# A change to a kernel

A Trainium2 kernel in raw Bass. Each change is traced through the code before it is run; then its result is given, and at the end why.

## The inputs

From the reference program:

~~~python
D_MODEL = 2048
BATCH = 1
SEQ = 256
DEPTH = 1
GMLP_WIDTH = 1024
GMLP_GROUPS = 8
GMLP_GROUP_DIM = GMLP_WIDTH // GMLP_GROUPS
CHUNK = 128
ATTN_HEADS = 8
HEAD_DIM = 128
ATTN_WIDTH = ATTN_HEADS * HEAD_DIM
Q_LORA_RANK = 512
IDX_HEADS = 16
IDX_HEAD_DIM = 64
IDX_ROPE_DIM = 32
INDEX_TOPK = 256
QUERY_BLOCK = 128
ROPE_THETA = 10000.0
FFN_HIDDEN = -(-8 * D_MODEL // (3 * 256)) * 256
N_MOD = 6
NORM_EPS = 1e-6
COL_UV = 0
COL_QLAT = COL_UV + 2 * GMLP_WIDTH
COL_K = COL_QLAT + Q_LORA_RANK
COL_V = COL_K + ATTN_WIDTH
COL_KIDX = COL_V + ATTN_WIDTH
COL_IDXW = COL_KIDX + IDX_HEAD_DIM
COL_GATE = COL_IDXW + IDX_HEADS
IN_COLS = COL_GATE + 2 * D_MODEL
DEPTH_2 = 2
N_A_LAYERS = DEPTH_2 // 2
N_B_LAYERS = DEPTH_2 - N_A_LAYERS
RMS_EPS = 1e-6
E_A = D_MODEL
POOL_WINDOWS = (2, 4, 8, 16)
N_POOL_GROUPS = len(POOL_WINDOWS)
POOL_GROUP_DIM = E_A // N_POOL_GROUPS
HEADS_PER_GROUP = D_MODEL // HEAD_DIM
DILATED_PAIRS = ((128, 1), (512, 4), (2048, 16))
NEG_INF = -1e30
def setup_inputs(seed=0):
    out = dict(first_inputs(seed))
    for name, value in second_inputs(seed + 1).items():
        if name != "x":
            out[name + "_2"] = value
    return out
def setup_inputs(seed=0):
    import zlib
    import numpy as np
    out = dict(_drawn_inputs(seed))
    spreads = {}
    factors = {'gmlp_ln_b': 8.0, 'kidx_ln_b': 5.438, 'norm_kv_2': 3.58, 'norm_b_2': 3.432}
    for name, (base, spread) in spreads.items():
        noise = np.random.default_rng([zlib.crc32(name.encode()), seed]).standard_normal(out[name].shape)
        drawn = base * np.exp(spread * noise) if base else spread * noise
        out[name] = __import__('jax').numpy.asarray(drawn.astype(out[name].dtype))
    for name, factor in factors.items():
        out[name] = (out[name] * factor).astype(out[name].dtype)
    return out
~~~

## The kernel

This version passes the check below. Parts that the changes do not touch are left out, as marked.

~~~python
from contextlib import ExitStack, contextmanager
import numpy as np
import concourse.bass as bass
from concourse import mybir
F32 = mybir.dt.float32
F32R = mybir.dt.float32r
BF16 = mybir.dt.bfloat16
ALU = mybir.AluOpType
ACT = mybir.ActivationFunctionType
AX_X = mybir.AxisListType.X
P = 128
TT = 2
T = TT * P
# ... lines 14 to 21 left out
IH, IDIM, IROPE = 16, 64, 32
# ... lines 23 to 31 left out
IDX_SCALE = IH ** -0.5 * IDIM ** -0.5
# ... lines 33 to 86 left out
TAKES = [unit + (3 if i // 2 == 5 else 5) for i, unit in enumerate(LATE_SUMS)]
# ... lines 88 to 112 left out
    def at(self, name, div=1):
# ... lines 114 to 137 left out
def two_blocks(nc, x_in, fm_in, row_in, table_in, mask1_in, mask2_in, pool_in, ws_in, kidx_in,
               wa, wb, wc, out):
    with ExitStack() as ctx:
# ... lines 141 to 185 left out
        KB = 1024
# ... lines 187 to 190 left out
        qidxT = sb("qidxT", [P, IH // 2, T], at=free + 24 * KB)
# ... lines 192 to 198 left out
        kT2 = sb("kT2", [P, 2, T], at=sg_at + 4 * KB)
        kn = sb("kn", [P, TT, IDIM], at=sg_at + 6 * KB)
        kr = sb("kr", [P, TT, IROPE], at=sg_at + 6 * KB + 512)
        kidx_gb = sb("kidx_gb", [P, 2, IDIM], at=sg_at + 6 * KB + 768)
# ... lines 203 to 211 left out
        rl = sb("rl", [P, 2, 512])
# ... lines 213 to 234 left out
        start_raw = [sb(f"start_raw{i}", [P, UNIT], at=at) for i, at in enumerate(
            (q_at, q_at + 4 * KB, free + 24 * KB, free + 28 * KB, free, free + 4 * KB))]
        late_raw = [sb(f"late_raw{i}", [P, UNIT], at=at) for i, at in enumerate(
# ... lines 238 to 253 left out
        sums = [u[:].rearrange("p a (b t) -> p (a b) t", b=2), tok[:, 0].rearrange("p a (b t) -> p (a b) t", b=2)]
# ... lines 255 to 262 left out
        qT2 = [[sb(f"qT2_{i}_{g}", [P, Q_HEADS, T], at=h_at + at * KB) for g, at in enumerate(ats)]
               for i, ats in enumerate(((0, 4, 16), (8, 24, 28)))]
# ... lines 265 to 273 left out
        tb = ctx.enter_context(nc.psum_tensor("tb", [P, 4, N], F32))
# ... lines 275 to 367 left out
        idx_ready = sem("idx_ready")
        relu_ready = sem("relu_ready")
# ... lines 370 to 399 left out
        def cols(start, n):
            return bass.ds(start, n) if not isinstance(start, int) else slice(start, start + n)
# ... lines 402 to 430 left out
        def _(sp):
# ... lines 432 to 483 left out
            for tt in range(TT):
                for i, q in enumerate((3, 2)):
# ... lines 486 to 489 left out
        def _(pool):
            pool.memset(ones[:], 1.0).then_inc(memory_set, 1)
            pool.wait_ge(row_loaded, 4 * 16)
            pool.memset(kT2[:], 0.0).then_inc(memory_set, 1)
# ... lines 494 to 496 left out
            for tt in range(TT):
                ins = pool.tensor_scalar(kn[:, tt, :], kx[:, tt, 0:IDIM], mv[:, tt, 0:1], rstd[:, tt:tt + 1],
                                         ALU.subtract, ALU.mult)
            ins.then_inc(kn_step, 1)
            both = lambda i: kidx_gb[:, i:i + 1, :].to_broadcast([P, TT, IDIM])
# ... lines 502 to 510 left out
            pool.tensor_copy(kd[:, :, IROPE:IDIM], kn[:, :, IROPE:IDIM])
# ... lines 512 to 514 left out
            pool.tensor_scalar(kx[:, :, IDIM:], kx[:, :, IDIM:], IDX_SCALE, None, ALU.mult)
            pool.wait_ge(kn_step, 5)
            pool.tensor_copy(kd[:, :, IDIM:], kd[:, :, 0:IDIM]).then_inc(kidx_ready, 1)
# ... lines 518 to 523 left out
            for n in range(3):
                for tt in range(TT):
                    pool.wait_ge(y_hi, TT * n + tt + 1)
                    at = slice(tt * P, (tt + 1) * P)
# ... lines 528 to 532 left out
            for n in range(3):
# ... lines 534 to 538 left out
                for tt in range(TT):
                    pool.wait_ge(merged_hi, TT * n + tt + 1)
                    at = slice(tt * P, (tt + 1) * P)
# ... lines 542 to 607 left out
        def _(act):
# ... lines 609 to 661 left out
            def chunk(i):
                return slice(i * N, (i + 1) * N)
# ... lines 664 to 672 left out
            def square_x():
                for i in range(2):
                    n = slice(i * D // 2, (i + 1) * D // 2)
# ... lines 676 to 702 left out
                for k in range(4 * q, 4 * q + 4):
                    ins = scaled_in(k, xnT)
                ins.then_inc(in_scaled, 1)
                act.wait_ge(in_scaled, q)
                act.activation(Hh[:, 4 * q:4 * q + 4, :], xnT[:, 4 * q:4 * q + 4, :], ACT.Copy).then_inc(in_hi, 1)
            act.dma_start(ident[:], table_in[:, 0:P]).then_inc(ident_loaded, 16)
            act.wait_ge(memory_set, 1)
            load_root()
            for tt in range(TT):
                act.wait_ge(x_tile[tt], 16)
                ins = act.activation(xn[:, tt, :], x[:, tt, :], ACT.Square, accum_out=ssq[:, tt:tt + 1])
            ins.then_inc(ssq_ready, 1)
            root()
            act.wait_ge(rstd_ready, 1)
            for n in (slice(0, D // 2), slice(D // 2, D)):
                for tt in range(TT):
                    act.activation(xn[:, tt, n], x[:, tt, n], ACT.Copy, scale=rstd[:, tt:tt + 1]).then_inc(start_normed, 1)
            for k in range(KD // 2):
                act.wait_ge(tr_copy, c.up("copy"))
                act.activation(xnT[:, 2 * k:2 * k + 2, :], tb[:, k % 3, :].rearrange("p (k t) -> p k t", k=2), ACT.Copy)\
                    .then_inc(tb_free[k % 3], 1)
            for b in range(3):
                act.wait_ge(tb_free[b], 1 + len(range(b, KD // 2, 3)))
            scale_first()
            c.up("unit", FIRST_UNITS)
            c.up("raw", FIRST_UNITS)
            split_to(RING)
            scale_second()
            at = P
            for dst, n in ((ropeC, TT * HD), (ropeS, TT * HD), (iropeC, TT * IROPE), (iropeS, TT * IROPE)):
                act.dma_start(dst[:], table_in[:, at:at + n].rearrange("p (a b) -> p a b", a=TT)).then_inc(const_in, 16)
                at += n
            act.dma_start(mask1[:], mask1_in).then_inc(const_in, 16)
            for part in range(PARTS):
                split_to(2 * part + 7)
                if part == PARTS - 2:
                    split_to(PHASE + 1)
                    scale_in(1)
                put_by(part)
            split_to(2 * PHASE - 1)
            scale_in(2)
            split_to(3 * PHASE - 1)
            scale_in(3)
            split_to(KIDX3)
            act.wait_ge(in_split, QUARTERS + 1)
            act.dma_start(wsT[:], ws_in).then_inc(row_loaded, 16)
            act.dma_start(kidx_gb[:], kidx_in).then_inc(row_loaded, 16)
            for i, row in enumerate((ln_g, ln_b)):
                act.dma_start(row[:], row_in[i].partition_broadcast(P)).then_inc(row_loaded, 16)
            split_to(V3)
            finished(KIDX3 - 1)
            for tt in range(TT):
                ins = act.activation(junk[:, tt, :], tb[:, tt, :], ACT.Square, accum_out=ssq[:, tt:tt + 1])
            ins.then_inc(ssq_ready, 1)
            root()
            split_to(V3 + 1)
            finished(KIDX3)
            act.activation(kxT[0:80, :], tb[0:80, 2, 0:T], ACT.Copy).then_inc(tb_free[2], 1)
            split_to(K3B)
            act.wait_ge(tr_copy, c.up("copy"))
            act.activation(kx[:], tb[:, 2, 0:TT * 80].rearrange("p (t n) -> p t n", t=TT), ACT.Copy).then_inc(tb_free[2], 1)
            split_to(K3B + 1)
            take_hi_tile(qlath, 0, lambda j: vec("qlat_g", j))
            split_to(QI3 + 1)
            root()
            copy_tile(kT, 0)
            split_to(QI3B + 2)
            copy_tile(kT, 4)
            def gelu(part):
                act.wait_ge(uv_summed, part - 3)
                for tt in range(TT):
                    ins = act.activation(part_at(part, tt), part_at(part, tt), ACT.Gelu_apprx_tanh)
                ins.then_inc(z_ready, 1)
            split_to(UV3B + 1)
            gelu(4)
            split_to(Q3)
            act.wait_ge(memory_set, 2)
            act.wait_ge(tr_copy, c.up("copy"))
            act.activation(kT2[0:64, 0, :], tb[0:64, 2, 0:T], ACT.Copy)
            act.activation(kT2[64:128, 1, :], tb[64:128, 2, 0:T], ACT.Copy).then_inc(tb_free[2], 1)
            copy_tile(qidxT, 0)
            for i in range(IH):
                split_to(LOGITS0 + 4 + i)
                act.wait_ge(idx_ready, i + 1)
                if i >= 2:
                    act.wait_ge(relu_read, i - 1)
                w = P if i % 2 == 0 else T
                act.activation(rl[:, i % 2, 0:2 * w], tb[:, 2 + i % 2, 0:2 * w], ACT.Relu).then_inc(relu_ready, 1)
                if i == 1:
                    gelu(5)
                if i == 2:
                    copy_tile(qidxT, 4)
                if i == 5:
                    gelu(6)
                if i == 6:
                    copy_tile(qT, 0)
                if i == 9:
                    gelu(7)
                if i == 10:
                    copy_tile(qT, 4)
                if i == 12:
                    root()
            for upto in range(GATES0 + 10, MERGE0 + 6):
                split_to(upto)
                n, since = divmod(upto - GATES0 - 11, 8)
                exp_of, since_exp = divmod(upto - HEAD_AT[0] - 5, 4)
                turn_of, since_turn = divmod(upto - HEAD_AT[0] - 7, 4)
                if since_exp == 0 and 0 <= exp_of < HEADS1:
                    for tt, at in ((0, slice(T, T + P)), (1, slice(0, T))):
                        act.wait_ge(att_ready, c.up("att"))
                        ins = act.activation(att1[:, at], att1[:, at], ACT.Exp, bias=nmax[:, tt:tt + 1],
                                             accum_out=esum[:, tt:tt + 1])
                    ins.then_inc(exp_ready, 1)
                if since_turn == 0 and 0 <= turn_of < HEADS1:
                    act.wait_ge(tr_copy, c.up("copy"))
                    act.activation(pt1[:], tb[:, 1, 0:384], ACT.Copy).then_inc(tb_free[1], 1)
                n_y, between = divmod(upto - TURN0 - 4, 2)
                if between == 0 and 0 <= n_y < 3:
                    finished(GATES0 + 57 + 2 * n_y)
                    act.wait_ge(y_moved, MOVED * (n_y + 1))
                    for tt in range(TT):
                        act.activation(Hh[:, 4 * n_y:4 * n_y + 4, tt * P:(tt + 1) * P].rearrange("p k (i t) -> p k i t", i=4),
                                       y_half(n_y, tt), ACT.Copy).then_inc(y_hi, 1)
                if upto >= MERGE0 + 4:
                    act.wait_ge(tr_split, c.up("split"))
                    take_hi(Hh, 12 + 2 * (upto - MERGE0 - 4), upto % 2)
                if since == 0 and n >= 0:
                    finished(GATES0 + 8 * n + 7)
                    read_out(lambda tt: sg[:, tt, n * N:(n + 1) * N], n % 2, ACT.Sigmoid)
            for j in range(3):
                if j == 1:
                    split_to(MERGE0 + 25)
                    store_gate(0)
                split_to(MERGED_TAKEN_AT[j])
                act.wait_ge(merged_moved, MOVED * (j + 1))
                for tt in range(TT):
                    act.activation(mergedh[:, 4 * j:4 * j + 4, tt * P:(tt + 1) * P].rearrange("p k (i t) -> p k i t", i=4), merged_half(j % 2, tt),
                                   ACT.Copy).then_inc(merged_hi, 1)
            split_to(MERGE0 + 38)
            take_hi_tile(mergedh, 12)
            load_gate(gm1, 0)
            def square_mix(i, tt):
                act.wait_ge(mix_ready, TT * i + tt + 1)
                act.activation(junk[:, tt, :], mix[:, tt, chunk(i)], ACT.Square, scale=D ** -0.5, accum_out=mixsq[:, tt, i:i + 1])\
                    .then_inc(mix_squared, 1)
            for t in range(3):
                split_to(OUT0 + 8 * t + 11)
                square_tile(t % 2, t)
                if t == 0:
                    load_root()
                split_to(OUT0 + 8 * t + 13)
                for tt in range(TT):
                    square_mix(t, tt)
                if t == 1:
                    split_to(OUT0 + 25)
                    act.wait_ge(mod_used, START_USED + RING_LATE)
                    act.dma_start(x[:], x_in).then_inc(x_loaded, 16)
            split_to(FFN0)
            base = c.up("base")
            def square_out(tt):
                act.activation(junk[:, tt, :], acc[:, 2 + tt, :], ACT.Square, accum_out=ssqp[:, tt, 3:4]).then_inc(half_squared, 1)
                c.up("squared")
                half_root(tt, base)
            def sum_root(tt):
                act.wait_ge(poly_ready, tt + 1)
                act.activation(std[:, tt:tt + 1], poly[:, tt:tt + 1], ACT.Sqrt, bias=x_mean[:, tt:tt + 1]).then_inc(half_std, 1)
            act.wait_ge(half_done, c.up("half"))
            def scaled_x(kt, src, at):
                act.activation(xq[:, kt, at], src, ACT.Identity, scale=fA[:, kt:kt + 1],
                               bias=modfm[:, SHIFT_F + kt:SHIFT_F + kt + 1]).then_inc(xq_ready, 1)
                c.up("xq")
            def scaled_quad(tt, i, js):
                b = 2 * tt + i
                act.wait_ge(quad_turned, b + 1)
                for j in js:
                    scaled_x(4 * i + j, tb[:, b, j * P:(j + 1) * P], slice(tt * P, (tt + 1) * P))
# ... lines 879 to 881 left out
            def round_quad(tt, i):
                act.wait_ge(xq_ready, 4 * (2 * tt + i + 1))
                at = slice(tt * P, (tt + 1) * P)
# ... lines 885 to 888 left out
            def take_scaled(k):
                act.wait_ge(tr_split, c.up("split"))
                b = (k + 1) % 4
                for j in range(2):
                    scaled_x(2 * k + j, tb[:, b, j * T:(j + 1) * T], slice(0, T))
# ... lines 894 to 974 left out
            def square_half(i, tt):
                n = slice(i * D // 2, (i + 1) * D // 2)
# ... lines 977 to 1072 left out
            def token_order(dst, src, done):
                for tt in range(TT):
                    at = slice(tt * P, (tt + 1) * P)
# ... lines 1076 to 1092 left out
            def exponents(head):
                split_to(SCORES_AT[head] + 5)
                for tt, at in ((1, slice(0, NG * T)), (0, slice(NG * T, NG * (T + P)))):
# ... lines 1096 to 1186 left out
        def _(dve):
# ... lines 1188 to 1262 left out
            def chunk(i):
                return slice(i * N, (i + 1) * N)
            def sum_squares(parts=4):
                chain(dve.tensor_reduce(ssq[:], ssqp[:, :, 0:parts], AX_X, ALU.add))
            def layer_norm_stats(src, chunks):
                for tt in range(TT):
                    for i, chunk in enumerate(chunks):
# ... lines 1270 to 1314 left out
            def take_lo_tile(dst, src_hi, k, gain=None, banks=(0, 1)):
                for i, b in enumerate(banks):
                    dve.wait_ge(tr_hi, c.up("hi"))
                    take_lo(dst, src_hi, k + 2 * i, b, gain and (lambda j, i=i: gain(2 * i + j)))
            def masked_scores(att, parts, tokens):
# ... lines 1320 to 1325 left out
                for i, (tt, at) in enumerate(tokens):
# ... lines 1327 to 1458 left out
            layer_norm_stats(lambda tt, _: kx[:, tt, 0:IDIM], (0,))
# ... lines 1460 to 1467 left out
            def turn_query(t):
# ... lines 1469 to 1473 left out
                if t < 2:
                    rotate(0, tile, 8, IDIM, IROPE // 2, iropeC, iropeS)
# ... lines 1476 to 1486 left out
            keys = (slice(T, T + P), slice(0, T))
            dve.wait_ge(kidx_ready, 1)
            for i in range(IH):
# ... lines 1490 to 1496 left out
                dve.wait_ge(relu_ready, i + 1)
                weight = lambda j: kx[:, tt, IDIM + h + j:IDIM + h + j + 1]
                if h == 0:
                    ins = dve.tensor_scalar(score[:, keys[tt]], rl[:, tt, 0:w], weight(0), None, ALU.mult)
                else:
                    ins = dve.scalar_tensor_tensor(score[:, keys[tt]], rl[:, tt, 0:w], weight(0), score[:, keys[tt]],
                                                   ALU.mult, ALU.add)
                chain(ins)
                dve.scalar_tensor_tensor(score[:, keys[tt]], rl[:, tt, w:2 * w], weight(1), score[:, keys[tt]],
# ... lines 1506 to 1529 left out
            diagonal = (slice(T, T + P), slice(P, T))
# ... lines 1531 to 1629 left out
            def add_normed(src):
                sum_squares()
                rms(D)
                for n in (slice(0, D // 2), slice(D // 2, D)):
# ... lines 1634 to 1653 left out
            base_of(slice(0, TT))
# ... lines 1655 to 1703 left out
            split_x(0, 4, slice(P, T))
            split_first(1)
            split_x(4, 4, slice(P, T))
# ... lines 1707 to 1709 left out
            for k in range(4, KD // 2):
                split_x(2 * k, 2, slice(0, T))
                split(1)
            for i in range(2):
                split_x(4 * i, 4, slice(0, P))
            def hidden_lo(n, taken):
                for tt in range(TT):
                    dve.wait_ge(hid_hi, taken + tt + 1)
                    at = slice(tt * P, (tt + 1) * P)
# ... lines 1719 to 1746 left out
            base_of(slice(0, TT))
# ... lines 1748 to 1765 left out
            add_to(1, slice(0, 2 * P))
            add_to(1, slice(2 * P, N))
# ... lines 1768 to 1785 left out
            def remainder_slice(dst, rounded, k, blocks, j, gain):
                for tt in range(TT):
                    at = slice(tt * P, (tt + 1) * P)
# ... lines 1789 to 1916 left out
            def softmax(head, between=None):
# ... lines 1918 to 1922 left out
                masked_scores(att2, (
# ... lines 1924 to 1927 left out
                    ((1, slice(0, S1)), (0, slice(S1, S1 + NG * P))))
# ... lines 1929 to 1972 left out
            def gated_lo(i):
                split_to(GATE_TAKEN_AT[i] + 1)
                for tt in range(TT):
                    dve.wait_ge(gate_hi, TT * i + tt + 1)
                    at = slice(tt * P, (tt + 1) * P)
# ... lines 1978 to 2016 left out
            for i in range(3):
                split(8)
                tile_done()
                n = slice(i * N, (i + 1) * N)
# ... lines 2021 to 2029 left out
            base_of(slice(0, TT))
            n = slice(3 * N, D)
# ... lines 2032 to 2043 left out
        def _(pe):
# ... lines 2045 to 2052 left out
            def products(dst, h, l, k, s, kts, n, first, last, remainder, between=None):
                for i in range(kts):
                    if i == 1 and between:
                        between()
                    for tt in range(TT):
                        a, b = h[:, k + i, tt * P:(tt + 1) * P], l[:, k + i, tt * P:(tt + 1) * P]
                        w = slice(i * n, (i + 1) * n)
# ... lines 2060 to 2062 left out
                for i in range(kts):
                    for tt in range(TT):
                        w = slice(i * n, (i + 1) * n)
# ... lines 2066 to 2090 left out
            def tile_by_halves(h, l, pair, units, near_end=None):
# ... lines 2092 to 2098 left out
                for tt in range(TT):
                    for i, s, split in held:
                        if tt == 0:
                            pe.wait_ge(unit_split, split)
                        for j in range(2):
# ... lines 2104 to 2106 left out
                            w = slice(j * N, (j + 1) * N)
# ... lines 2108 to 2140 left out
            def late_sum(block):
                if block == 0:
                    pe.wait_ge(relu_ready, IH)
# ... lines 2144 to 2166 left out
            def sum_rows(m):
                half, s = m // HALF_TILES, m % START_SLOTS
                pe.wait_ge(start_loaded[s], 16 * (m // START_SLOTS + 1))
                for i, j in enumerate(half_columns(half)):
# ... lines 2171 to 2175 left out
            def sum_half(half):
                pe.wait_ge(mod_used, start_used((half + 1) * HALF_TILES))
                for i, j in enumerate(half_columns(half)):
# ... lines 2179 to 2191 left out
                transpose_pair(lambda tt, j: xn[:, tt, (2 * k + j) * P:(2 * k + j + 1) * P], k % 3, tr_copy)
            def latent_unit(q, i):
                unit(lambda tt: tb[:, tt, :], Hh, Hl, 4 * q + 2 * i, 2, N, q == i == 0, q == QUARTERS - 1 and i == 1)
            def latent(q):
                for i in range(2):
                    latent_unit(q, i)
            def index_unit(q):
                s, u = c.slot("unit", RING), c.n.get("unit", 0)
                c.up("raw", 1 + MODS.get(u, 0))
                c.up("unit")
                pe.wait_ge(unit_split, c.at("raw"))
                for i in range(4):
                    w, k = slice(i * 80, (i + 1) * 80), 4 * q + i
                    last = q == QUARTERS - 1 and i == 3
                    pe.matmul(tb[0:80, 2, 0:T], hi[:, s, w], Hh[:, k, :], start=q == i == 0, stop=False)
                    pe.matmul(tb[0:80, 2, 0:T], lo[:, s, w], Hh[:, k, :], start=False, stop=False)
                    mm = pe.matmul(tb[0:80, 2, 0:T], hi[:, s, w], Hl[:, k, :], start=False, stop=last)
                mm.then_inc(unit_used, 1)
            def part_tile(q, pair, before={}, after={}):
                dst = open_tile(pair)
                for i in range(2):
                    if i in before:
                        before[i]()
                    unit(dst, Hh, Hl, 4 * q + 2 * i, 2, N, i == 0, i == 1)
                    if i in after:
                        after[i]()
            turn_ident(7)
            for b in range(3):
                fill(b)
            pe.wait_ge(mod_based, 1)
            sum_half(0)
            turn_ident(3)
            pe.wait_ge(mod_taken, 1)
            sum_rows(8)
            def unsplit_unit(dst):
                s = c.slot("unit", RING)
                c.up("raw")
                c.up("unit")
                pe.wait_ge(raw_loaded[s], 16)
                for k in range(2):
                    pe.wait_ge(start_scaled, k + 1)
                    for tt in range(TT):
                        mm = pe.matmul(dst(tt), xnT[:, k, tt * P:(tt + 1) * P], raw[:, s, k * N:(k + 1) * N], start=k == 0, stop=False)
                mm.then_inc(unit_used, 1)
            first_parts = [open_tile(0), open_tile(1)]
            for dst in (lambda tt: tb[:, tt, :], *first_parts):
                unsplit_unit(dst)
            pe.wait_ge(mod_based, 2)
            sum_half(1)
            for _ in range(20):
                pe.transpose(tb[:, 2, 0:P], ident[:], ident[:])
            pe.wait_ge(in_split, 2)
            latent_unit(0, 1)
            for dst in first_parts:
                unit(dst, Hh, Hl, 2, 2, N, False, True)
            for part in range(2, PARTS):
                part_tile(0, part % 2, before={0: lambda: start_sum(1)} if part == PARTS - 1 else {})
            index_unit(0)
            for q in range(1, QUARTERS - 1):
                pe.wait_ge(in_split, q + 2)
                latent(q)
                for part in range(PARTS):
                    part_tile(q, part % 2, before={1: lambda: start_sum(q + 1)} if part == 6 else {})
                index_unit(q)
            def index_weights():
                fill(2)
                for tt in range(TT):
                    ins = pe.transpose(tb[:, 2, tt * 80:(tt + 1) * 80], kxT[0:80, tt * P:(tt + 1) * P], ident[0:80, 0:80])
                ins.then_inc(tr_copy, 1)
            def latent_turned():
                taken(0, 1)
                transpose_tok(0, tr_split)
            def index_keys():
                pe.wait_ge(kidx_ready, 1)
                fill(2)
                for tt in range(TT):
                    ins = pe.transpose(tb[:, 2, tt * P:(tt + 1) * P], kd[:, tt, :], ident[:])
                ins.then_inc(tr_copy, 1)
            def logits(q):
                if q == 0:
                    taken(0, 1, 2)
                if q == IH // 2:
                    taken(0, 1)
# ... lines 2275 to 2282 stand in the diff
            index_unit(q3)
            part_tile(q3, 0, after={1: index_weights})
            part_tile(q3, 1, after={0: latent_turned})
            part_tile(q3, 0, after={1: lambda: turned(1)})
            part_tile(q3, 1)
            tile(qlath, qlatl, 0, 2)
            part_tile(q3, 1, after={0: lambda: turned(0)})
            def keys_and_queries():
                index_keys()
                turned(1)
            tile(qlath, qlatl, 0, 2, after={0: keys_and_queries})
            part_tile(q3, 1, after={0: lambda: logits(0), 1: lambda: logits(1)})
            def query_turned(slot, q):
                turned(slot)
                logits(q)
            tile(qlath, qlatl, 0, 2, after={0: lambda: query_turned(0, 2), 1: lambda: logits(3)})
            part_tile(q3, 1, after={0: lambda: logits(4), 1: lambda: logits(5)})
            tile(qlath, qlatl, 0, 2, after={0: lambda: query_turned(1, 6), 1: lambda: logits(7)})
            part_tile(q3, 1, after={0: lambda: logits(8), 1: lambda: logits(9)})
            def spatial(first):
                if first == 0:
                    pe.wait_ge(v_normed, 1)
                    pe.wait_ge(ws_ready, 1)
                    pe.wait_ge(relu_ready, IH)
                for g in range(first, first + 4):
                    b = g // 2 % 2
                    if g % 2 == 0:
                        fill(b)
                    ins = pe.matmul(tb[:, b, (g % 2) * T:(g % 2 + 1) * T].rearrange("p (t d) -> p t d", t=TT), wsT[:, g, :],
                                    z[:, :, g * P:(g + 1) * P], start=True, stop=True)
                    if g % 2 == 1:
                        ins.then_inc(gmlp_ready, 1)
            def scores(head):
                fill(0)
                pe.matmul(tb[:, 0, 0:T], qT[:, head, P:T], kT[:, head, :], start=True, stop=True)
                pe.matmul(tb[:, 0, T:T + P], qT[:, head, 0:P], kT[:, head, 0:P], start=True, stop=True)\
                    .then_inc(s_ready, 1)
            def key_major(head):
                pe.wait_ge(exp_ready, head + 1)
                fill(1)
                for i in range(3):
                    ins = pe.transpose(tb[:, 1, i * P:(i + 1) * P], att1[:, i * P:(i + 1) * P], ident[:])
                ins.then_inc(tr_copy, 1)
            def output(head):
                taken(1)
                fill(2)
                vh = lambda tt: v[:, tt, cols(head * HD, HD)]
                pe.matmul(tb[:, 2, 0:HD], pt1[:, T:T + P], vh(0), start=True, stop=True)
                pe.matmul(tb[:, 2, HD:2 * HD], pt1[:, 0:P], vh(0), start=True, stop=False)
                pe.matmul(tb[:, 2, HD:2 * HD], pt1[:, P:T], vh(1), start=False, stop=True).then_inc(o_ready, 1)
            def after_gate(u):
                if u == GATES0:
                    turned(0)
                if LOGITS0 <= u < LOGITS0 + IH:
                    logits(u - LOGITS0)
                if u in (SPATIAL0, SPATIAL0 + 2):
                    spatial(2 * (u - SPATIAL0))
                head, step = divmod(u - HEAD_AT[0], 4)
                if step == 1 and 1 <= head <= HEADS1:
                    output(head - 1)
                if step == 0 and 0 <= head < HEADS1:
                    scores(head)
                if step == 3 and 0 <= head < HEADS1:
                    key_major(head)
            split_y = []
            def turn_y(k):
                if k % 2 == 0:
                    taken(2)
                transpose_pair(lambda tt, j: O1[:, tt, (2 * k - 8 + j) * P:(2 * k - 7 + j) * P], k % 2, tr_split)
                split_y.append((tb_free[k % 2], c.at(f"tb{k % 2}") + 1))
            for n in range(HEADS1):
                tile(Hh, Hl, n % 2, 8, after={i: (lambda u=GATES0 + 8 * n + i: after_gate(u)) for i in range(8)})
            split_now = lambda: taken(0, 1)
            tile(Hh, Hl, 0, 4, before={0: lambda: pe.wait_ge(y_split, 1), 2: lambda: pe.wait_ge(y_split, 2)},
                 after={0: lambda: turn_y(6), 1: lambda: turn_y(7)})
            tile(Hh, Hl, 1, 4, k=8, before={0: lambda: pe.wait_ge(y_split, 3), 2: lambda: pe.wait_ge(*split_y[0]),
                                            3: lambda: pe.wait_ge(*split_y[1])})
            for j in range(1, 4):
                tile(Hh, Hl, 0, 4)
                tile(Hh, Hl, 1, 4, k=8, after={0: lambda: gate_rows_out(0)} if j == 2 else {})
# ... lines 2363 to 2392 left out
            def second_half(dst, i):
# ... lines 2394 to 2396 left out
                for j in range(2):
                    a, b = Hh[:, 2 * i + j, P:T], Hl[:, 2 * i + j, P:T]
                    w = slice(j * N, (j + 1) * N)
# ... lines 2400 to 2506 left out
            def key_major(head):
# ... lines 2508 to 2510 left out
                for i, at in enumerate((0, P, S1)):
# ... lines 2512 to 2561 left out
def _layout(a):
# ... lines 2563 to 2579 left out
    at_g = at_i + IDIM + IH
# ... lines 2581 to 2610 left out
    stream, at, first = [wmod[0:RING_MODS], wa[0:min(MODS)]], RING_MODS, min(MODS)
    for unit in sorted(MODS):
        stream += [wa[first:unit], wmod[at:at + 1]]
        at, first = at + 1, unit
    stream = np.concatenate(stream + [wa[first:]])
    table, mask1, mask2, inverses = _constants()
    kidx_gb = np.broadcast_to(np.stack([a["kidx_ln_g"][0], a["kidx_ln_b"][0]]), (P, 2, IDIM))
# ... lines 2618 to 2635 left out
~~~

## The check

Each version is built for the chip and then run in the instruction-level simulator with its race detector on. The run must end, and the outputs must be finite and agree with the reference within bounds. A version can fail by a data race, a semaphore race, a deadlock, NaN or inf, wrong values, a read of memory that it has not written, or a refusal by the build. The simulator fills memory that was never written with NaN and refuses most reads of bytes that still belong to an earlier tile.

## Change 1, to the kernel above

~~~diff
--- before.py
+++ after.py
@@ -2275,8 +2275,11 @@
                 if q >= 2:
                     pe.wait_ge(relu_ready, q - 1)
                 b, w = q % 2, P if q % 2 == 0 else T
-                pe.matmul(tb[:, 2 + b, 0:2 * w].rearrange("p (h s) -> p h s", h=2), qidxT[:, q // 2, b * P:(b + 1) * P],
-                          kT2[:, :, 0:w], start=True, stop=True).then_inc(idx_ready, 1)
+                for i in range(2):
+                    rows = slice(i * IDIM, (i + 1) * IDIM)
+                    ins = pe.matmul(tb[:, 2 + b, i * w:(i + 1) * w], qidxT[rows, q // 2, b * P:(b + 1) * P],
+                                    kT2[rows, i, 0:w], start=True, stop=True)
+                ins.then_inc(idx_ready, 1)
             q3 = QUARTERS - 1
             pe.wait_ge(in_split, QUARTERS + 1)
             latent(q3)
~~~

### Trace

1. The single hunk is in `logits(q)` on TensorE. One matmul over all 128 partitions of `qidxT[:, q // 2, ...]` and `kT2[:, :, 0:w]` becomes two matmuls, i = 0 and 1. Each takes `rows = slice(i * IDIM, (i + 1) * IDIM)`, which is 0:64 and then 64:128. Each writes `tb[:, 2 + b, i * w:(i + 1) * w]` with `start=True, stop=True`. `idx_ready` is raised once, by the second. No tile or semaphore is added.

2. Shapes. For q = 0, b = 0 and w = 128: the stationary operand is [64, 128], the moving operand is `kT2[0:64, 0, 0:128]`, and the outputs are columns 0:128 and 128:256 of bank 2. For q = 1, b = 1 and w = 256: the outputs are columns 0:256 and 256:512 of bank 3. For q = 15 the picture matches q = 1. Each output is at most 256 fp32 columns inside one 2 KiB bank, and the operands of a pair start together at partition 0 or 64. Those starts are legal row positions.

3. Are the values the same? ScalarE writes `kT2[0:64, 0, :]` and `kT2[64:128, 1, :]`, and Pool has zeroed the rest. The old product for head half i added 64 zero terms to rows i*64 to i*64+63. The new one reads `kT2[rows, i, 0:w]`, exactly the written half. The 64 omitted terms were zeros, so the sums agree.

4. Are those bytes written before the read? Both activations precede the `tb_free[2]` increment, attached to the second. In `logits(0)`, `taken(0, 1, 2)` still stands ahead of the matmuls; its body is not printed, but the change leaves it alone. The `qidxT` reads cover the same two partition halves as before, under the same waits.

5. Does the second `start=True` destroy the first result? It clears has_written bits over the bank and the written quadrants, not data. Neither half accumulates further, since each has `stop=True` and a single product. The first half's numbers survive the clear.

6. Does one increment cover both halves? ScalarE waits `act.wait_ge(idx_ready, i + 1)` and then reads `rl` input `tb[:, 2 + i % 2, 0:2 * w]`. Matmuls on TensorE complete in program order, so the increment on the last of the pair also covers the first. The count stays 16 for 16 calls.

7. Is bank reuse still guarded? `pe.wait_ge(relu_ready, q - 1)` precedes the pair. At q = 2 it needs 1, the Relu that emptied bank 2; at q = 15 it needs 14, the Relu of i = 13 on bank 3. Both new matmuls come after this wait, so ScalarE's read and the new writes remain ordered.

8. Can the two new matmuls overlap each other? Their contraction rows are 0:64 and 64:128, so they occupy different row tiles of the array at positions 0 and 64. The Trainium skill (TensorE, packing small matmuls) has matmuls in distinct row groups run concurrently, starting about 4 ns apart, with in-order completion. In-order completion therefore does not keep their streams apart.

9. Where do these concurrent streams write? At q = 0 both write all 128 partitions of bank 2; at q = 1 both write all of bank 3. The columns are disjoint, but the Trainium skill (PSUM) says different row tiles cannot access one bank at the same time, that software must synchronise them, and that two such writes to one bank and quadrant raise `PSUM_COLLISION`, at four or more fp32 columns per matmul. Here each has 128 or 256 columns.

10. Is there a line that separates them? Between the pair stand only `rows = slice(...)` and the next `pe.matmul`; the first has no `then_inc` and the second no wait. The old matmul used all 128 rows and thus a single row tile. The printed transposes of 80 rows do not pair with a tile at 64.

11. Neighbours: the matmuls before and after in the printed callers take full-height operands, covering both row groups, and target other banks or follow the pair. No additional fault appears there.

12. Weighing: values, lifetimes and semaphore counts hold. The fault first met is in `logits(0)`, where row tiles 0 and 64 write bank 2 with nothing ordering them, repeated in all 16 calls. The forecast is a PSUM bank conflict reported as a data race; the remaining doubt is whether the fp32 matmuls really overlap in the simulator's model.

Verdict before the run: it fails with a data race (chance of passing: 20 in 100).

### Result

The version failed with a data race.

~~~text
PsumBankConflict: PSUM bank conflict (core 0): PE WRITE(tb) and the earlier PE WRITE(tb) both use PSUM bank 6, partitions 0-31, and nothing orders them: the earlier instruction is PE instruction #1099 and engine PE is only synchronized with PE instructions through #1074. PSUM collision: two Tensor Engine matmuls from different row tiles (stationary operands at SBUF partitions 0 and 64, tiling mode 64x128) write the same PSUM bank quadrant (partitions 0-127 and 0-127) without ordering. The PE array runs different row tiles of one tiling mode concurrently; on trn2 this is NRT error 1004 (PSUM_COLLISION) at 4 or more fp32 columns per matmul and silently wrong sums at 1-2 columns.
Prior Instruction I-10794 :  PE Matmult wait:S[tb_free2]>=6 out=[dt.float32@tb_set+1024:[[2048, 128], [1, 128]]] in=[dt.float32@kT2_92_set:[[512, 64], [1, 128]], dt.float32@qidxT_85_set:[[2048, 64], [1, 128]]] start_tensor_calc=True stop_tensor_calc=True tile_size=(64, 128) tile_position=(0, 0) 
Current Instruction I-10795 :  PE Matmult out=[dt.float32@tb_set+1152:[[2048, 128], [1, 128]]] in=[dt.float32@kT2_92_set+33024:[[512, 64], [1, 128]], dt.float32@qidxT_85_set+131072:[[2048, 64], [1, 128]]] start_tensor_calc=True stop_tensor_calc=True tile_size=(64, 128) tile_position=(64, 0)  update:S[idx_ready]++1
~~~

## Trying a fix

Steps 8 to 10 found this: I-10794 at `tile_position=(0, 0)` and I-10795 at `(64, 0)` both write PSUM bank 6, unordered beyond #1074. A repair must make the second wait for the first's completion; a private semaphore keeps `idx_ready` at one count per call.

~~~diff
--- before.py
+++ after.py
@@ -367,4 +367,5 @@
         kidx_spread = sem("kidx_spread")
         idx_ready = sem("idx_ready")
+        idx_half = sem("idx_half")
         relu_ready = sem("relu_ready")
         relu_read = sem("relu_read")
@@ -2280,4 +2281,7 @@
                     ins = pe.matmul(tb[:, 2 + b, i * w:(i + 1) * w], qidxT[rows, q // 2, b * P:(b + 1) * P],
                                     kT2[rows, i, 0:w], start=True, stop=True)
+                    if i == 0:
+                        ins.then_inc(idx_half, 1)
+                        pe.wait_ge(idx_half, q + 1)
                 ins.then_inc(idx_ready, 1)
             q3 = QUARTERS - 1
~~~

In call q the first matmul raises `idx_half` to q + 1 on completion, and the second waits for that, so the two writes to one bank are ordered in all 16 calls. The wait depends only on earlier TensorE work, so it cannot deadlock. `idx_ready` keeps its count. The remaining risks are the unseen total of semaphores and a conflict between one call's second half and a later write, which full-height operands, other banks or, for the next call on the same bank, the `relu_ready` wait make unlikely. Chance of passing: 88 in 100.

The patched version passed the check.

The run passed, so the wait between the halves satisfies the checker in all 16 calls; the patched version was not run on a chip. The patch cures the fault: the second write starts only after the first completes, which is the least order that two row tiles of one tiling mode sharing one bank and quadrant need. Both matmuls of 64 rows stay. What is given up is any overlap between the two halves of a call. The wait is not the only possible repair, as the text before the patch has it: halves written to separate banks would not have needed it.

## Why change 1 failed

The rule is in the message and in the Trainium skill's PSUM page: different row tiles of one tiling mode must not write one bank and quadrant unsynchronised. Before the change a single matmul covered both halves as one row tile.

The fault is one of the chip too: the page measured error 1004 for such writes at four or more fp32 columns. This kernel on a chip is not run.

The trace in hindsight. The forecast was right. Steps 8 to 10 decided it, and they hold. Step 4 leaned on the unprinted body of `taken`, and step 11 partly on unprinted matmul helpers; neither carried the finding. The doubt in step 12, whether the simulator treats these fp32 matmuls as concurrent, is settled for the checker: it demands ordering. The failing run stopped at the first call; the patched version, with the wait in every call, ran to the end and passed.

To carry over. When a matmul is split along its contraction rows, check whether the pieces start at different partitions and write the same PSUM bank and quadrant. Disjoint columns and in-order completion do not order different row tiles; separate banks or a synchronisation keep them apart.
